# Extra tensor-engine warm-up matmuls before routing, and pinned issue order for the final PSUM-to-SBUF copies

A Trainium2 kernel in Tile, reviewed for correctness before it was run.

## The reference

~~~python
import jax, jax.numpy as jnp
from jax import lax
import numpy as np
D_MODEL = 1024
BATCH = 1
SEQ = 256
DEPTH = 1
N_MIXERS = 2
N_META = 16
POOL_WINDOWS = (2, 4, 8, 16)
POOL_GROUPS = len(POOL_WINDOWS)
POOL_GROUP_DIM = D_MODEL // POOL_GROUPS
MAX_WIN = max(POOL_WINDOWS)
HEAD_DIM = 64
N_HEADS = D_MODEL // HEAD_DIM
ATTN_BLOCK = 128
NEG_INF = -1e30
N_EXPERTS = 32
TOP_K = 4
D_EXPERT = D_MODEL
SWIGLU_LIMIT = 7.0
SWIGLU_ALPHA = 1.702
EXPERT_ROW_BLOCK = 256
DEEPNORM_ALPHA = (2 * DEPTH) ** 0.25
DEEPNORM_BETA = (8 * DEPTH) ** -0.25
LN_EPS = 1e-5
N_POOL_LAYERS = (DEPTH + N_MIXERS - 1) // N_MIXERS
N_FOX_LAYERS = DEPTH // N_MIXERS
kernel_name = 'hybrid_pool_fox_moe_deepnorm'
def layer_norm(x, g, b):
    xf = x.astype(jnp.float32)
    mu = jnp.mean(xf, axis=-1, keepdims=True)
    var = jnp.mean(jnp.square(xf - mu), axis=-1, keepdims=True)
    y = (xf - mu) * lax.rsqrt(var + LN_EPS) * g.astype(jnp.float32) + b.astype(jnp.float32)
    return y.astype(x.dtype)
def pool_mixer(x, pool_w, pool_scale):
    bsz, length, _ = x.shape
    xf = x.astype(jnp.float32)
    cs = jnp.cumsum(jnp.pad(xf, ((0, 0), (MAX_WIN + 1, 0), (0, 0))), axis=1)
    hi = cs[:, MAX_WIN + 1:MAX_WIN + 1 + length]
    pos = jnp.arange(length)
    means = []
    for g, w in enumerate(POOL_WINDOWS):
        sl = slice(g * POOL_GROUP_DIM, (g + 1) * POOL_GROUP_DIM)
        lo = cs[:, MAX_WIN + 1 - w:MAX_WIN + 1 - w + length, sl]
        cnt = jnp.minimum(pos + 1, w).astype(jnp.float32)[None, :, None]
        means.append((hi[..., sl] - lo) / cnt)
    u = jnp.concatenate(means, axis=-1) - xf
    u = u.reshape(bsz, length, POOL_GROUPS, POOL_GROUP_DIM)
    y = jnp.einsum('blgc,gcd->blgd', u, pool_w.astype(jnp.float32))
    y = y.reshape(bsz, length, D_MODEL) * pool_scale.astype(jnp.float32)
    return y.astype(x.dtype)
def fox_mixer(x, w_in, b_f, w_out):
    bsz, length, _ = x.shape
    proj = x @ w_in
    q = proj[..., :D_MODEL]
    k = proj[..., D_MODEL:2 * D_MODEL]
    v = proj[..., 2 * D_MODEL:3 * D_MODEL]
    log_f = jax.nn.log_sigmoid((proj[..., 3 * D_MODEL:] + b_f).astype(jnp.float32))
    pad = ATTN_BLOCK - N_META
    padded_len = pad + length
    n_blocks = padded_len // ATTN_BLOCK
    def to_heads(t):
        t = jnp.pad(t, ((0, 0), (pad, 0), (0, 0)))
        return t.reshape(bsz, padded_len, N_HEADS, HEAD_DIM).transpose(0, 2, 1, 3)
    qh, kh, vh = to_heads(q), to_heads(k), to_heads(v)
    c = jnp.cumsum(jnp.pad(log_f, ((0, 0), (pad, 0), (0, 0))), axis=1).transpose(0, 2, 1)
    key_pos = jnp.arange(padded_len)
    scale = HEAD_DIM ** -0.5
    def attend_block(i):
        start = i * ATTN_BLOCK
        qb = lax.dynamic_slice_in_dim(qh, start, ATTN_BLOCK, axis=2)
        cb = lax.dynamic_slice_in_dim(c, start, ATTN_BLOCK, axis=2)
        q_pos = start + jnp.arange(ATTN_BLOCK)
        logits = jnp.einsum('bhqd,bhkd->bhqk', qb, kh).astype(jnp.float32) * scale
        logits = logits + (cb[..., :, None] - c[..., None, :])
        mask = (key_pos[None, :] <= q_pos[:, None]) & (key_pos[None, :] >= pad)
        logits = jnp.where(mask, logits, NEG_INF)
        p = jax.nn.softmax(logits, axis=-1).astype(vh.dtype)
        return jnp.einsum('bhqk,bhkd->bhqd', p, vh)
    o = lax.map(attend_block, jnp.arange(n_blocks))
    o = o.transpose(1, 0, 3, 2, 4).reshape(bsz, padded_len, D_MODEL)[:, pad:]
    return o @ w_out
def clamped_swiglu(h):
    gate = jnp.minimum(h[..., :D_EXPERT], SWIGLU_LIMIT)
    up = jnp.clip(h[..., D_EXPERT:], -SWIGLU_LIMIT, SWIGLU_LIMIT)
    return gate * jax.nn.sigmoid(SWIGLU_ALPHA * gate) * (up + 1.0)
def moe(x, router_w, router_b, w1, b1, w2, b2):
    bsz, length, d = x.shape
    xt = x.reshape(-1, d)
    n_tok = xt.shape[0]
    logits = (xt @ router_w + router_b).astype(jnp.float32)
    top_v, top_i = lax.top_k(logits, TOP_K)
    gates = jax.nn.softmax(top_v, axis=-1).astype(x.dtype)
    n_copies = n_tok * TOP_K
    flat_e = top_i.reshape(-1)
    flat_tok = jnp.arange(n_copies, dtype=jnp.int32) // TOP_K
    flat_g = gates.reshape(-1)
    order = jnp.argsort(flat_e)
    sorted_e = flat_e[order]
    counts = jnp.bincount(flat_e, length=N_EXPERTS)
    starts = jnp.cumsum(counts) - counts
    padded = (counts + EXPERT_ROW_BLOCK - 1) // EXPERT_ROW_BLOCK * EXPERT_ROW_BLOCK
    pad_ends = jnp.cumsum(padded)
    pad_starts = pad_ends - padded
    dest = pad_starts[sorted_e] + (jnp.arange(n_copies) - starts[sorted_e])
    n_blocks = -(-n_copies // EXPERT_ROW_BLOCK) + N_EXPERTS
    n_rows = n_blocks * EXPERT_ROW_BLOCK
    row_tok = jnp.full((n_rows,), n_tok, jnp.int32).at[dest].set(flat_tok[order])
    row_g = jnp.zeros((n_rows,), x.dtype).at[dest].set(flat_g[order])
    block_e = jnp.minimum(
        jnp.searchsorted(pad_ends, jnp.arange(n_blocks) * EXPERT_ROW_BLOCK, side='right'),
        N_EXPERTS - 1)
    x_ext = jnp.concatenate([xt, jnp.zeros((1, d), xt.dtype)], axis=0)
    def expert_rows(args):
        tok, g, e = args
        h = x_ext[tok] @ w1[e] + b1[e]
        return (clamped_swiglu(h) @ w2[e] + b2[e]) * g[:, None]
    y = lax.map(expert_rows, (row_tok.reshape(n_blocks, EXPERT_ROW_BLOCK),
                              row_g.reshape(n_blocks, EXPERT_ROW_BLOCK), block_e))
    out = jax.ops.segment_sum(y.reshape(n_rows, d), row_tok, num_segments=n_tok + 1)[:n_tok]
    return out.reshape(bsz, length, d)
def setup_inputs(seed: int = 0) -> dict:
    key = jax.random.key(seed)
    ks = jax.random.split(key, 15)
    d, e, f, h = D_MODEL, N_EXPERTS, D_EXPERT, N_HEADS
    nrm = jax.random.normal
    x = nrm(ks[0], (BATCH, SEQ, d), jnp.float32)
    meta_tokens = nrm(ks[1], (N_META, d), jnp.float32)
    pool_w = nrm(ks[2], (N_POOL_LAYERS, POOL_GROUPS, POOL_GROUP_DIM, POOL_GROUP_DIM), jnp.float32) * (POOL_GROUP_DIM ** -0.5 * DEEPNORM_BETA)
    pool_scale = 1.0 + 0.02 * nrm(ks[3], (N_POOL_LAYERS, d), jnp.float32)
    col_scale = jnp.concatenate([jnp.ones((2 * d,), jnp.float32),
                                 jnp.full((d,), DEEPNORM_BETA, jnp.float32),
                                 jnp.ones((h,), jnp.float32)])
    attn_w_in = nrm(ks[4], (N_FOX_LAYERS, d, 3 * d + h), jnp.float32) * (d ** -0.5) * col_scale
    attn_b_f = jax.random.uniform(ks[5], (N_FOX_LAYERS, h), jnp.float32, minval=1.0, maxval=4.0)
    attn_w_out = nrm(ks[6], (N_FOX_LAYERS, d, d), jnp.float32) * (d ** -0.5 * DEEPNORM_BETA)
    ln_g = 1.0 + 0.02 * nrm(ks[7], (DEPTH, 2, d), jnp.float32)
    ln_b = 0.01 * nrm(ks[8], (DEPTH, 2, d), jnp.float32)
    router_w = nrm(ks[9], (DEPTH, d, e), jnp.float32) * (d ** -0.5)
    router_b = 0.01 * nrm(ks[10], (DEPTH, e), jnp.float32)
    w1 = nrm(ks[11], (DEPTH, e, d, 2 * f), jnp.float32) * (d ** -0.5)
    b1 = 0.01 * nrm(ks[12], (DEPTH, e, 2 * f), jnp.float32)
    w2 = nrm(ks[13], (DEPTH, e, f, d), jnp.float32) * (f ** -0.5 * DEEPNORM_BETA)
    b2 = 0.01 * nrm(ks[14], (DEPTH, e, d), jnp.float32)
    return {'x': x, 'meta_tokens': meta_tokens, 'pool_w': pool_w, 'pool_scale': pool_scale,
            'attn_w_in': attn_w_in, 'attn_b_f': attn_b_f, 'attn_w_out': attn_w_out,
            'ln_g': ln_g, 'ln_b': ln_b, 'router_w': router_w, 'router_b': router_b,
            'w1': w1, 'b1': b1, 'w2': w2, 'b2': b2}
def reference(x, meta_tokens, pool_w, pool_scale, attn_w_in, attn_b_f, attn_w_out,
              ln_g, ln_b, router_w, router_b, w1, b1, w2, b2):
    bsz = x.shape[0]
    meta = jnp.broadcast_to(meta_tokens.astype(x.dtype)[None], (bsz, N_META, D_MODEL))
    h = jnp.concatenate([meta, x], axis=1)
    for i in range(DEPTH):
        j = i // N_MIXERS
        if i % N_MIXERS == 0:
            mix = pool_mixer(h, pool_w[j], pool_scale[j])
        else:
            mix = fox_mixer(h, attn_w_in[j], attn_b_f[j], attn_w_out[j])
        h = layer_norm(DEEPNORM_ALPHA * h + mix, ln_g[i, 0], ln_b[i, 0])
        ffn = moe(h, router_w[i], router_b[i], w1[i], b1[i], w2[i], b2[i])
        h = layer_norm(DEEPNORM_ALPHA * h + ffn, ln_g[i, 1], ln_b[i, 1])
    return h[:, N_META:]
_drawn_inputs = setup_inputs
def setup_inputs(seed=0):
    import zlib
    import numpy as np
    out = dict(_drawn_inputs(seed))
    spreads = {}
    factors = {'meta_tokens': 2.838,
     'pool_scale': 3.574,
     'router_b': 3.761,
     'b1': 8.0,
     'b2': 8.0,
     'ln_b': 2.736}
    for name, (base, spread) in spreads.items():
        noise = np.random.default_rng([zlib.crc32(name.encode()), seed]).standard_normal(out[name].shape)
        drawn = base * np.exp(spread * noise) if base else spread * noise
        out[name] = __import__('jax').numpy.asarray(drawn.astype(out[name].dtype))
    for name, factor in factors.items():
        out[name] = (out[name] * factor).astype(out[name].dtype)
    return out
~~~

## The kernel before

This version passed the check below.

~~~python
from contextlib import ExitStack
import concourse.bass as bass
import concourse.tile as tile
from concourse import mybir
from concourse.bass import ds
from concourse.masks import make_identity
from concourse._compat import with_exitstack
F32 = mybir.dt.float32
BF16 = mybir.dt.bfloat16
I32 = mybir.dt.int32
U32 = mybir.dt.uint32
AF = mybir.ActivationFunctionType
ALU = mybir.AluOpType
AX = mybir.AxisListType
P = 128
D = 1024
SEQ = 256
NT = SEQ // P
N_META = 16
WINDOWS = (2, 4, 8, 16)
G = len(WINDOWS)
GD = D // G
E = 32
K = 4
CAP = 64
KC = D // P
LIMIT = 7.0
SWIGLU_ALPHA = 1.702
DN_ALPHA = 2.0 ** 0.25
EPS = 1e-5
W_BUFS = 8
WARM = 4
LEN = N_META + SEQ
AUX = 5 * KC + E + KC * E
@with_exitstack
def moe_trunk(ctx: ExitStack, tc: tile.TileContext, x, pool_w, aux_in, b1_in, w1, w2, b2, out):
    nc = tc.nc
    const = ctx.enter_context(tc.tile_pool(name="const", bufs=1))
    small = ctx.enter_context(tc.tile_pool(name="small", bufs=2))
    mid = ctx.enter_context(tc.tile_pool(name="mid", bufs=2))
    wpool = ctx.enter_context(tc.tile_pool(name="wpool", bufs=W_BUFS))
    psum = ctx.enter_context(tc.tile_pool(name="psum", bufs=1, space=bass.MemoryType.PSUM))
    def bank(tag, bufs):
        return psum.tile([P, 512], F32, tag=tag, name=f"ps_{tag}", bufs=bufs)
    def bank_h():
        return bank("h", 2)
    def bank_t():
        return bank("t", 2)
    def bank_y():
        return bank("y", 1)
    def bank_m():
        return bank("m", 1)
    def bank_o():
        return bank("o", 2)
    ident = const.tile([P, P], F32, name="ident")
    make_identity(nc, ident)
    slots = const.tile([P, CAP], F32, name="slots")
    eids = const.tile([P, E], F32, name="eids")
    ones_f = const.tile([P, P], F32, name="ones_f")
    nc.vector.memset(ones_f, 1.0)
    eps_in = const.tile([P, 1], F32, name="eps_in")
    nc.vector.memset(eps_in, EPS / DN_ALPHA ** 2)
    eps_out = const.tile([P, 1], F32, name="eps_out")
    nc.vector.memset(eps_out, EPS)
    root = const.tile([P, 1], F32, name="root")
    ones_b = const.tile([P, P], BF16, name="ones_b")
    nc.vector.memset(ones_b, 1.0)
    before = const.tile([P, P], BF16, name="before")
    h = const.tile([P, NT, D], F32, name="h")
    b2r = const.tile([E, D], F32, name="b2r")
    aux = const.tile([P, AUX], F32, name="aux")
    b1 = const.tile([P, 2 * KC * E], F32, name="b1")
    psT, g0T, b0T, g1T, b1nT = (aux[:, i * KC:(i + 1) * KC] for i in range(5))
    rb = aux[:, 5 * KC:5 * KC + E]
    rw = aux[:, 5 * KC + E:].rearrange("p (k e) -> p k e", e=E)
    b1T = b1.rearrange("p (c e u) -> p c e u", c=KC, u=2)
    gates = const.tile([P, NT, E], F32, name="gates")
    place = const.tile([P, NT, E], F32, name="place")
    over = const.tile([1, 1], I32, name="over")
    def spread(row, i, p):
        for k in range(4):
            nc.tensor.matmul(p[:, k * P:(k + 1) * P], lhsT=row[:, 4 * i + k:4 * i + k + 1].to_broadcast([P, P]),
                             rhs=ident, start=True, stop=True)
        return p
    def columns():
        return [mid.tile([P, KC // 2, 2 * CAP], F32, tag=f"xg{i}", name=f"xg{i}") for i in range(2)]
    def stats(st, z, i):
        nc.vector.bn_stats(st[:, i, :], z[i])
    def moments(z, mv, st=None):
        if st is None:
            st = small.tile([P, 2, 6], F32, name="ln_st")
            for i in range(2):
                stats(st, z, i)
        nc.vector.bn_aggr(mv, st)
    def rstd(mv, eps):
        v = small.tile([P, NT], F32, name="ln_v")
        y = small.tile([P, NT], F32, name="ln_y")
        a = small.tile([P, NT], F32, name="ln_a")
        nc.scalar.activation(a, mv[:, :, 1], AF.Sqrt, bias=eps)
        nc.vector.tensor_scalar(v, mv[:, :, 1], eps, -0.5, op0=ALU.add, op1=ALU.mult)
        nc.vector.reciprocal(y, a)
        nc.vector.tensor_mul(a, y, y)
        nc.vector.tensor_mul(a, a, v)
        nc.vector.scalar_tensor_tensor(y, a, 1.5, y, op0=ALU.add, op1=ALU.mult)
        return y
    def halves(t):
        return [t[:, i:i + 512] for i in range(0, D, 512)]
    def dispatch(places, d):
        for i, n in ((0, 2), (2, 1)):
            for t in range(NT):
                nc.vector.tensor_tensor(d[:, t, i:i + n], slots.unsqueeze(1).to_broadcast([P, n, CAP]),
                                        places[:, t, 0:n].unsqueeze(2).to_broadcast([P, n, CAP]), op=ALU.is_equal)
    g1_b = const.tile([P, D], F32, name="g1_b")
    b1_b = const.tile([P, D], F32, name="b1_b")
    xg0 = columns()
    d0 = mid.tile([P, NT, 3, CAP], F32, tag="disp", name="d0")
    with tc.tile_pool(name="pro", bufs=1) as pro:
        xT = pro.tile([P, KC, LEN], F32, name="xT")
        zT = xT[:, :, N_META:]
        pw = pro.tile([P, G, 2, GD], F32, name="pw")
        xv = x.rearrange("p (k s) -> p k s", k=KC)
        pv = pool_w.rearrange("p (g c d) -> p g c d", g=G, c=2)
        nc.sync.dma_start(out=aux, in_=aux_in)
        for i in (1, 0):
            nc.sync.dma_start(out=xT[:, 4 * i:4 * i + 4], in_=xv[:, 4 * i:4 * i + 4])
            nc.sync.dma_start(out=pw[:, 2 * i:2 * i + 2], in_=pv[:, 2 * i:2 * i + 2])
        nc.sync.dma_start(out=b1, in_=b1_in)
        nc.scalar.dma_start(out=b2r, in_=b2)
        diff = pro.tile([P, P], F32, name="diff")
        nc.gpsimd.iota(diff, pattern=[[1, P]], base=0, channel_multiplier=-1, allow_small_or_imprecise_dtypes=True)
        nc.gpsimd.iota(slots, pattern=[[1, CAP]], base=0, channel_multiplier=0, allow_small_or_imprecise_dtypes=True)
        nc.gpsimd.iota(eids, pattern=[[1, E]], base=0, channel_multiplier=0, allow_small_or_imprecise_dtypes=True)
        nc.vector.tensor_scalar(before, diff, 0.0, None, op0=ALU.is_gt)
        def warm(n):
            p = bank_t()
            for _ in range(n):
                w = nc.tensor.matmul(p, lhsT=ones_f, rhs=ones_f.unsqueeze(1).to_broadcast([P, 4, P]),
                                     start=True, stop=True)
            return w
        w = warm(WARM)
        nc.scalar.activation(root, eps_in, AF.Sqrt)
        rg = pro.tile([P, KC, 2 * E], F32, name="rg")
        minus = pro.tile([P, P], F32, name="minus")
        nc.vector.memset(minus, -1.0)
        nc.vector.tensor_tensor(rg[:, :, :E], rw, g0T.unsqueeze(2).to_broadcast([P, KC, E]), op=ALU.mult)
        nc.vector.tensor_tensor(rg[:, :, E:], rw, b0T.unsqueeze(2).to_broadcast([P, KC, E]), op=ALU.mult)
        pc = bank_y()
        with tc.issue_after(w.ins):
            for k in range(KC):
                w = nc.tensor.matmul(pc[:, :2 * E], lhsT=minus, rhs=rg[:, k, :], start=(k == 0), stop=(k == KC - 1))
        with tc.issue_after(w.ins):
            warm(2)
        cg = pro.tile([P, 2 * E], F32, name="cg")
        nc.scalar.copy(cg, pc[:, :2 * E])
        psc = pro.tile([P, KC], F32, name="psc")
        for g, wd in enumerate(WINDOWS):
            nc.scalar.mul(psc[:, 2 * g:2 * g + 2], psT[:, 2 * g:2 * g + 2], 1.0 / (wd * DN_ALPHA))
        uT = pro.tile([P, G, 2, SEQ], F32, name="uT")
        def pool(g):
            wd = WINDOWS[g]
            v = xT[:, 2 * g:2 * g + 2]
            n, s = 1, v
            while 2 * n < wd:
                s2 = pro.tile([P, 2, LEN], F32, tag=f"s{n % 3}", name="s2")
                nc.vector.tensor_tensor(s2[:, :, 2 * n - 1:], s[:, :, 2 * n - 1:], s[:, :, n - 1:LEN - n], op=ALU.add)
                s, n = s2, 2 * n
            o, lo = uT[:, g], N_META
            if wd == 2:
                nc.vector.tensor_tensor(o, v[:, :, lo - 1:LEN - 1], v[:, :, lo:], op=ALU.subtract)
            else:
                nc.vector.tensor_tensor(o, s[:, :, lo:], s[:, :, lo - n:LEN - n], op=ALU.add)
                nc.vector.scalar_tensor_tensor(o, v[:, :, lo:], -float(wd), o, op0=ALU.mult, op1=ALU.add)
        def mix(g, p):
            for c2 in range(2):
                for c in range(2):
                    nc.tensor.matmul(p[:, c2 * SEQ:(c2 + 1) * SEQ], lhsT=pw[:, g, c, c2 * P:(c2 + 1) * P],
                                     rhs=uT[:, g, c, :], start=(c == 0), stop=(c == 1))
        def sum_up(g, p):
            for c2 in range(2):
                k = 2 * g + c2
                nc.vector.scalar_tensor_tensor(zT[:, k], p[:, c2 * SEQ:(c2 + 1) * SEQ], psc[:, k:k + 1], zT[:, k],
                                               op0=ALU.mult, op1=ALU.add)
        pz = {g: b() for g, b in ((3, bank_h), (2, bank_h), (1, bank_m), (0, bank_y))}
        for g in (3, 2, 1, 0):
            pool(g)
            mix(g, pz[g])
            if g == 1:
                sum_up(3, pz[3])
        for g in (2, 1, 0):
            sum_up(g, pz[g])
        nc.vector.tensor_sub(cg[:, E:], rb, cg[:, E:])
        zs = [[bank_t() for _ in range(NT)], [bank_o() for _ in range(NT)]]
        mv = pro.tile([P, NT, 2], F32, name="mv")
        sts = [pro.tile([P, 2, 6], F32, name=f"st{t}") for t in range(NT)]
        def turn(i):
            for t in range(NT):
                for k in range(4):
                    nc.tensor.transpose(zs[i][t][:, k * P:(k + 1) * P], zT[:, 4 * i + k, t * P:(t + 1) * P], ident)
                nc.vector.bn_stats(sts[t][:, i, :], zs[i][t])
        turn(1)
        pls = [bank_h() for _ in range(NT)]
        for t in range(NT):
            for k in range(4, KC):
                nc.tensor.matmul(pls[t][:, :E], lhsT=zT[:, k, t * P:(t + 1) * P], rhs=rg[:, k, :E],
                                 start=(k == 4), stop=False)
        turn(0)
        for t in range(NT):
            for k in range(4):
                nc.tensor.matmul(pls[t][:, :E], lhsT=zT[:, k, t * P:(t + 1) * P], rhs=rg[:, k, :E],
                                 start=False, stop=(k == 3))
        for t in range(NT):
            nc.vector.bn_aggr(mv[:, t, :], sts[t])
        rs = rstd(mv, eps_in)
        nmr = pro.tile([P, NT], F32, name="nmr")
        nc.vector.scalar_tensor_tensor(nmr, mv[:, :, 0], -1.0, rs, op0=ALU.mult, op1=ALU.mult)
        logits = pro.tile([P, NT, E], F32, name="logits")
        top_v = pro.tile([P, NT, 8], F32, name="top_v")
        top_i = pro.tile([P, NT, 8], U32, name="top_i")
        top_f = pro.tile([P, NT, 8], F32, name="top_f")
        neg = pro.tile([P, NT], F32, name="neg")
        ex = pro.tile([P, NT, K], F32, name="ex")
        exs = pro.tile([P, NT], F32, name="exs")
        eq = pro.tile([P, NT, K, E], F32, name="eq")
        mask = pro.tile([P, NT, E], F32, name="mask")
        mask_b = pro.tile([P, NT, E], BF16, name="mask_b")
        for t in range(NT):
            nc.vector.scalar_tensor_tensor(logits[:, t, :], cg[:, :E], mv[:, t, 0:1], pls[t][:, :E],
                                           op0=ALU.mult, op1=ALU.add)
            nc.vector.scalar_tensor_tensor(logits[:, t, :], logits[:, t, :], rs[:, t:t + 1], cg[:, E:],
                                           op0=ALU.mult, op1=ALU.add)
        for i in range(2):
            for t in range(NT):
                nc.scalar.activation(h[:, t, i * 512:(i + 1) * 512], zs[i][t], AF.Identity,
                                     scale=rs[:, t:t + 1], bias=nmr[:, t:t + 1])
        def last_row(row, dst):
            for i in range(2):
                nc.scalar.copy(dst[:, i * 512:(i + 1) * 512], spread(row, i, bank_y()))
        last_row(g1T, g1_b)
        for t in range(NT):
            nc.vector.max(top_v[:, t, :], logits[:, t, :])
            nc.vector.max_index(top_i[:, t, :], top_v[:, t, :], logits[:, t, :])
        nc.vector.tensor_copy(top_f, top_i)
        for t in range(NT):
            nc.vector.tensor_tensor(eq[:, t], eids.unsqueeze(1).to_broadcast([P, K, E]),
                                    top_f[:, t, :K].unsqueeze(2).to_broadcast([P, K, E]), op=ALU.is_equal)
            nc.vector.tensor_reduce(mask[:, t, :], eq[:, t].rearrange("p k e -> p e k"), axis=AX.X, op=ALU.add)
        nc.vector.tensor_copy(mask_b, mask)
        pp = bank_m()
        nc.tensor.matmul(pp[:, 0:E], lhsT=before, rhs=mask_b[:, 0, :], start=True, stop=True)
        nc.tensor.matmul(pp[:, E:2 * E], lhsT=before, rhs=mask_b[:, 1, :], start=True, stop=False)
        nc.tensor.matmul(pp[:, E:2 * E], lhsT=ones_b, rhs=mask_b[:, 0, :], start=False, stop=True)
        nc.tensor.matmul(pp[0:1, 2 * E:3 * E], lhsT=ones_b[:, 0:1], rhs=mask_b[:, 0, :], start=True, stop=False)
        nc.tensor.matmul(pp[0:1, 2 * E:3 * E], lhsT=ones_b[:, 0:1], rhs=mask_b[:, 1, :], start=False, stop=True)
        nc.vector.scalar_tensor_tensor(place, pp[:, :2 * E].rearrange("p (t e) -> p t e", t=NT), 1.0, mask,
                                       op0=ALU.add, op1=ALU.mult)
        nc.vector.tensor_scalar_add(place, place, -1.0)
        dispatch(place[:, :, 0:2], d0)
        df = d0.rearrange("p t i s -> p t (i s)")
        for k0 in range(0, KC, 2):
            p = bank_t() if k0 < 4 else bank_o()
            for k in range(2):
                kk = k0 + k
                for t in range(NT):
                    gl = nc.tensor.matmul(p[:, k * P:(k + 1) * P], lhsT=h[:, t, kk * P:(kk + 1) * P],
                                          rhs=df[:, t, :2 * CAP], start=(t == 0), stop=(t == NT - 1))
            for k in range(2):
                kk = k0 + k
                if kk < 4:
                    gx = nc.scalar.activation(xg0[0][:, kk, :], p[:, k * P:(k + 1) * P], AF.Identity,
                                              scale=g0T[:, kk:kk + 1], bias=b0T[:, kk:kk + 1])
                else:
                    nc.vector.tensor_scalar(xg0[1][:, kk - 4, :], p[:, k * P:(k + 1) * P], g0T[:, kk:kk + 1],
                                            b0T[:, kk:kk + 1], op0=ALU.mult, op1=ALU.add)
        nc.vector.tensor_scalar_mul(neg, top_v[:, :, 0], -1.0)
        with tc.issue_after(gx.ins):
            for t in range(NT):
                nc.scalar.activation(ex[:, t, :], top_v[:, t, :K], AF.Exp, bias=neg[:, t:t + 1],
                                     accum_out=exs[:, t:t + 1])
        nc.vector.reciprocal(exs, exs)
        for t in range(NT):
            nc.vector.tensor_scalar_mul(ex[:, t, :], ex[:, t, :], exs[:, t:t + 1])
            nc.vector.tensor_mul(eq[:, t], eq[:, t], ex[:, t, :].unsqueeze(2).to_broadcast([P, K, E]))
            nc.vector.tensor_reduce(gates[:, t, :], eq[:, t].rearrange("p k e -> p e k"), axis=AX.X, op=ALU.add)
        most = small.tile([1, 1], F32, name="most")
        nc.vector.tensor_reduce(most, pp[0:1, 2 * E:3 * E], axis=AX.X, op=ALU.max)
        nc.vector.tensor_copy(over, most)
    def whole_norm():
        for row, op in ((g0T, ALU.mult), (b0T, ALU.add)):
            for i in range(2):
                p = spread(row, i, bank_t())
                for t in range(NT):
                    sl = h[:, t, i * 512:(i + 1) * 512]
                    nc.vector.tensor_tensor(sl, sl, p, op=op)
        last_row(b1nT, b1_b)
    work = ctx.enter_context(tc.tile_pool(name="work", bufs=1))
    acc = work.tile([P, NT, D], F32, name="acc")
    def load_w1(src):
        v = src.rearrange("(i p j) f -> i p j f", p=P, j=2)
        ts = []
        for i in range(KC // 2):
            wt = wpool.tile([P, 2, 2 * D], F32, tag="w", name="w1t")
            nc.sync.dma_start(out=wt, in_=v[i])
            ts.append(wt)
        return lambda k: ts[k // 2][:, k % 2, :]
    def load_w2(src):
        v = src.rearrange("(i p j) f -> i p j f", p=P, j=4)
        ts = []
        for i in range(KC // 4):
            wt = wpool.tile([P, 4, D], F32, tag="w", name="w2t")
            nc.sync.dma_start(out=wt, in_=v[i])
            ts.append(wt)
        return lambda k: ts[k // 4][:, k % 4, :].rearrange("p (c o s) -> p o c s", c=2, o=2)
    def load_w2_halves(src):
        v = src.rearrange("(i p j) f -> i p j f", p=P, j=4)
        ts = []
        for c in range(2):
            wt = wpool.tile([P, KC, 512], F32, tag="w", name="w2h")
            for k in range(0, KC, 2):
                i, j = divmod(k, 4)
                nc.sync.dma_start(out=wt[:, k:k + 2, :], in_=v[i, :, j:j + 2, c * 512:(c + 1) * 512])
            ts.append(wt)
        return ts
    def dispatched(places):
        d = mid.tile([P, NT, 3, CAP], F32, tag="disp", name="disp")
        dispatch(places, d)
        return d.rearrange("p t i s -> p t (i s)")
    def gather(d):
        xg = columns()
        for k0 in range(0, KC, 4):
            p = bank_o() if k0 else bank_m()
            for k in range(4):
                cs = slice((k0 + k) * P, (k0 + k + 1) * P)
                for t in range(NT):
                    nc.tensor.matmul(p[:, k * P:(k + 1) * P], lhsT=h[:, t, cs], rhs=d[:, t, :2 * CAP],
                                     start=(t == 0), stop=(t == NT - 1))
            nc.scalar.copy(xg[k0 // 4].rearrange("p k s -> p (k s)"), p)
        return xg
    def slot_rows(d, gate):
        s = work.tile([P, 2, SEQ], F32, tag="srow", name="srow", bufs=2)
        sg = work.tile([P, 2, 2], F32, tag="sgate", name="sgate", bufs=2)
        p = bank_m()
        for v in range(2):
            for t in range(NT):
                nc.tensor.transpose(p[:, (v * NT + t) * P:(v * NT + t + 1) * P],
                                    d[:, t, v * CAP:v * CAP + P], ident)
        nc.scalar.copy(s.rearrange("p v t -> p (v t)"), p)
        p = bank_m()
        for v in range(2):
            for t in range(NT):
                nc.tensor.matmul(p[:, 2 * v:2 * v + 2], lhsT=d[:, t, v * CAP:v * CAP + P], rhs=gate[:, t, :],
                                 start=(t == 0), stop=(t == NT - 1))
        nc.vector.tensor_copy(sg.rearrange("p v i -> p (v i)"), p[:, :4])
        return s, sg
    def mlp_in(xcols, w1k):
        ph = [bank_h() for _ in range(2)]
        for k in range(KC):
            wk = w1k(k)
            for u in range(2):
                for hf in range(2):
                    last[0] = nc.tensor.matmul(ph[u][hf * CAP:(hf + 1) * CAP], lhsT=xcols(k),
                                               rhs=wk[:, u * D + hf * 512:u * D + (hf + 1) * 512],
                                               start=(k == 0), stop=(k == KC - 1))
        return ph
    def swiglu(ph, bias):
        pre = []
        for u in range(2):
            hs = work.tile([P, 512], F32, tag="hs", name="hs", bufs=3)
            nc.scalar.copy(hs, ph[u])
            pt = bank_t()
            for j in range(4):
                nc.tensor.transpose(pt[:, j * P:(j + 1) * P], hs[:, j * P:(j + 1) * P], ident)
            a = work.tile([P, KC, CAP], F32, tag=f"a{u}", name=f"a{u}", bufs=1)
            nc.vector.tensor_add(a, pt.rearrange("p (c s) -> p c s", s=CAP),
                                 bias[:, :, u].unsqueeze(2).to_broadcast([P, KC, CAP]))
            pre.append(a)
        gate, up = pre
        nc.vector.tensor_scalar_min(gate, gate, LIMIT)
        sig = work.tile([P, KC, CAP], F32, tag="sig", name="sig", bufs=1)
        nc.scalar.activation(sig, gate, AF.Sigmoid, scale=SWIGLU_ALPHA)
        nc.vector.tensor_scalar(up, up, LIMIT, -LIMIT, op0=ALU.min, op1=ALU.max)
        nc.vector.tensor_mul(gate, gate, sig)
        act = work.tile([P, KC, CAP], F32, tag="act", name="act", bufs=2)
        nc.vector.scalar_tensor_tensor(act.rearrange("p c s -> p (c s)"), up.rearrange("p c s -> p (c s)"), 1.0,
                                       gate.rearrange("p c s -> p (c s)"), op0=ALU.add, op1=ALU.mult)
        return act
    def rows_of(o, i):
        r = (o ^ i) * CAP
        return slice(r, r + CAP)
    def out_evac(py, y, cols, sg, i):
        for o in range(2):
            r = rows_of(o, i)
            if o:
                nc.scalar.activation(y[r, o, cols], py[o], AF.Copy, scale=sg[r, o, i:i + 1])
            else:
                nc.vector.tensor_scalar_mul(y[r, o, cols], py[o], sg[r, o, i:i + 1])
    def mlp_out(act, w2k, y, sg, i):
        p = bank_y()
        py = [p[rows_of(o, i)] for o in range(2)]
        for n in range(KC):
            hf, j = divmod(n, 4)
            wk = w2k(n)
            for o in range(2):
                nc.tensor.matmul(py[o], lhsT=act[:, 2 * j + hf, :], rhs=wk[:, o],
                                 start=(n == 0), stop=(n == KC - 1))
        out_evac(py, y, slice(0, 512), sg, i)
    def mlp_out_half(act, wt, y, sg, i, c):
        py = [bank_t()[rows_of(o, i), :256] for o in range(2)]
        for n in range(KC):
            hf, j = divmod(n, 4)
            for o in range(2):
                nc.tensor.matmul(py[o], lhsT=act[:, 2 * j + hf, :], rhs=wt[:, n, o * 256:(o + 1) * 256],
                                 start=(n == 0), stop=(n == KC - 1))
        out_evac(py, y, slice(c * 256, (c + 1) * 256), sg, i)
    def outputs():
        return work.tile([P, 2, 512], F32, tag="y", name="y", bufs=2)
    def combine(y, s):
        for t in range(NT):
            for o in range(2):
                p = bank_o()
                nc.tensor.matmul(p, lhsT=s[:, o, t * P:(t + 1) * P], rhs=y[:, o, :], start=True, stop=True)
                a = acc[:, t, :].rearrange("p (c o s) -> p o c s", c=2, o=2)[:, o]
                nc.vector.tensor_add(a, a, p.rearrange("p (c s) -> p c s", c=2))
    def add_bias():
        p = bank_m()
        for t in range(NT):
            nc.tensor.transpose(p[:E, t * P:(t + 1) * P], gates[:, t, :], ident)
        gT = work.tile([E, SEQ], F32, name="gT")
        nc.scalar.copy(gT, p[:E, :SEQ])
        for t in range(NT):
            for i in range(2):
                p = bank_o()
                sl = slice(i * 512, (i + 1) * 512)
                nc.tensor.matmul(p, lhsT=gT[:, t * P:(t + 1) * P], rhs=b2r[:, sl], start=True, stop=True)
                nc.vector.scalar_tensor_tensor(acc[:, t, sl], h[:, t, sl], DN_ALPHA, p,
                                               op0=ALU.mult, op1=ALU.add)
    def store(z, g, b, sts=(None, None)):
        mv, os = small.tile([P, NT, 2], F32, name="ln_mv"), []
        for t in range(NT):
            moments(z[t], mv[:, t, :], sts[t])
            os.append([o.rearrange("p k s -> p (k s)") for o in columns()])
        rs = rstd(mv, eps_out)
        for t in range(NT):
            for i in range(2):
                nc.vector.scalar_tensor_tensor(os[t][i], z[t][i], mv[:, t, 0:1], halves(g)[i],
                                               op0=ALU.subtract, op1=ALU.mult)
        for t in range(NT):
            for i in range(2):
                nc.vector.scalar_tensor_tensor(os[t][i], os[t][i], rs[:, t:t + 1], halves(b)[i],
                                               op0=ALU.mult, op1=ALU.add)
                nc.sync.dma_start(out=out[t * P:(t + 1) * P, i * 512:(i + 1) * 512], in_=os[t][i])
    def overflow():
        with tc.For_i(0, E, 1) as e:
            pe = work.tile([P, NT, 2], F32, tag="pe", name="pe", bufs=2)
            ge = work.tile([P, NT, 2], F32, tag="ge", name="ge", bufs=2)
            be = work.tile([P, KC, 1, 2], F32, tag="be", name="be", bufs=2)
            nc.vector.tensor_copy(pe[:, :, 0:1], place[:, :, ds(e, 1)])
            nc.vector.tensor_scalar_add(pe[:, :, 1:2], place[:, :, ds(e, 1)], -float(CAP))
            for i in range(2):
                nc.vector.tensor_copy(ge[:, :, i:i + 1], gates[:, :, ds(e, 1)])
            nc.vector.tensor_copy(be, b1T[:, :, ds(e, 1), :])
            w1k = load_w1(w1[ds(e, 1)].rearrange("e d f -> (e d) f"))
            w2k = load_w2(w2[ds(e, 1)].rearrange("e d f -> (e d) f"))
            for c in range(1, SEQ // CAP, 2):
                nc.vector.tensor_scalar_add(pe, pe, -float(CAP if c == 1 else 2 * CAP))
                d = dispatched(pe)
                xg = gather(d)
                s, sg = slot_rows(d, ge)
                y = outputs()
                for i in range(2):
                    ph = mlp_in(lambda k: xg[k // 4][:, k % 4, i * CAP:(i + 1) * CAP], w1k)
                    mlp_out(swiglu(ph, be[:, :, 0, :]), w2k, y, sg, i)
                combine(y, s)
    pairs, acts, w2s, last = {}, {}, {}, [None]
    def prepare(pair):
        d = dispatched(place[:, :, 2 * pair:2 * pair + 2])
        pairs[pair] = d, gather(d)
    def finish(e):
        pair, i = divmod(e, 2)
        if e == 0:
            with tc.issue_after(first):
                pairs[0] = *slot_rows(df, gates[:, :, 0:2]), outputs()
        elif i == 0:
            pairs[pair] = *slot_rows(pairs[pair][0], gates[:, :, e:e + 2]), outputs()
        s, sg, y = pairs[pair]
        mlp_out(acts[e], w2s[e], y, sg, i)
    pairs[0] = df, xg0
    first = None
    for e in range(E):
        pair, i = divmod(e, 2)
        w1k = load_w1(w1[e])
        if e:
            w2s[e - 1] = load_w2(w2[e - 1])
        if i == 0:
            xg = pairs[pair][1]
        ph = mlp_in(lambda k: xg[k // 4][:, k % 4, i * CAP:(i + 1) * CAP], w1k)
        if e == 0:
            first = last[0].ins
            with tc.issue_after(first):
                whole_norm()
                add_bias()
        else:
            finish(e - 1)
        acts[e] = swiglu(ph, b1T[:, :, e, :])
        if e == E - 1:
            nc.scalar.activation(root, acts[e][:, 0, 0:1], AF.Sqrt, scale=0.0, bias=eps_out)
        if i and e + 1 < E:
            prepare(pair + 1)
        if e >= 2 and i == 0:
            s, _, y = pairs[pair - 1]
            combine(y, s)
    wts = load_w2_halves(w2[E - 1])
    z = [[bank_h() for _ in range(2)], [bank_o() for _ in range(2)]]
    sts = [small.tile([P, 2, 6], F32, name="ln_st") for _ in range(NT)]
    for t in range(NT):
        for c in range(2):
            nc.tensor.matmul(z[t][c], lhsT=ident, rhs=acc[:, t, c * 512:(c + 1) * 512], start=True, stop=False)
    s, sg, y = pairs[E // 2 - 1]
    for c in range(2):
        mlp_out_half(acts[E - 1], wts[c], y, sg, 1, c)
        for t in range(NT):
            for o in range(2):
                nc.tensor.matmul(z[t][c][:, o * 256:(o + 1) * 256], lhsT=s[:, o, t * P:(t + 1) * P],
                                 rhs=y[:, o, c * 256:(c + 1) * 256], start=False, stop=(o == 1))
            stats(sts[t], z[t], c)
    store(z, g1_b, b1_b, sts)
    for t in range(NT):
        for b in range(2):
            nc.scalar.copy(acc[:, t, b * 512:(b + 1) * 512], z[t][b])
    n_over = nc.values_load(over[0:1, 0:1], min_val=0, max_val=SEQ)
    with tc.If(n_over > CAP):
        overflow()
        store([halves(acc[:, t, :]) for t in range(NT)], g1_b, b1_b)
def kernel(**inputs):
    import numpy as np
    import concourse.bacc as bacc
    from concourse.bass_utils import run_bass_kernel_spmd
    f = {n: np.asarray(a) for n, a in inputs.items()}
    pw = f["pool_w"].reshape(G, 2, P, GD).transpose(2, 0, 1, 3).reshape(P, -1)
    b1t = f["b1"].reshape(E, 2, 2, 4, P).transpose(4, 3, 2, 0, 1).reshape(P, -1)
    aux = [f["pool_scale"].reshape(KC, P).T, f["ln_g"].reshape(2, KC, P)[0].T, f["ln_b"].reshape(2, KC, P)[0].T,
           f["ln_g"].reshape(2, KC, P)[1].T, f["ln_b"].reshape(2, KC, P)[1].T,
           np.broadcast_to(f["router_b"].reshape(1, E), (P, E)),
           f["router_w"].reshape(KC, P, E).transpose(1, 0, 2).reshape(P, -1)]
    x = np.concatenate([f["meta_tokens"], f["x"].reshape(SEQ, D)])
    laid = {
        "x": x.T.reshape(KC, P, LEN).transpose(1, 0, 2).reshape(P, -1),
        "pool_w": pw,
        "aux": np.concatenate(aux, axis=1),
        "b1": b1t,
        "w1": f["w1"].reshape(E, KC // 2, 2, P, 2 * D).transpose(0, 1, 3, 2, 4).reshape(E, D, 2 * D),
        "w2": f["w2"].reshape(E, KC // 4, 4, P, D).transpose(0, 1, 3, 2, 4).reshape(E, D, D),
        "b2": f["b2"].reshape(E, D),
    }
    nc = bacc.Bacc("TRN2", target_bir_lowering=False, num_devices=1)
    arrays, args = {}, []
    for name, a in laid.items():
        a = np.ascontiguousarray(a)
        arrays[f"in_{name}"] = a
        args.append(nc.dram_tensor(f"in_{name}", a.shape, mybir.dt.from_np(a.dtype), kind="ExternalInput").ap())
    args.append(nc.dram_tensor("out", (SEQ, D), F32, kind="ExternalOutput").ap())
    with tile.TileContext(nc) as tc:
        moe_trunk(tc, *args)
    r = run_bass_kernel_spmd(nc, [arrays], core_ids=[0])
    return r.results[0]["out"].reshape(1, SEQ, D)
~~~

## The change

The change keeps the tensor engine busy while the vector engine picks the top experts, by issuing three throwaway matmuls into the `m` bank behind the last matmul of `spread`. `warm` now takes its bank from the caller, so the same helper serves both places. At the end, the copies of `z` into `acc`, which only the overflow path needs, are queued on the scalar engine behind the square root of the final layer norm. The root therefore no longer waits behind copies that the common path does not use.

~~~diff
--- before.py
+++ after.py
@@ -78,10 +78,10 @@
     place = const.tile([P, NT, E], F32, name="place")
     over = const.tile([1, 1], I32, name="over")
     def spread(row, i, p):
         for k in range(4):
-            nc.tensor.matmul(p[:, k * P:(k + 1) * P], lhsT=row[:, 4 * i + k:4 * i + k + 1].to_broadcast([P, P]),
-                             rhs=ident, start=True, stop=True)
+            spread.last = nc.tensor.matmul(p[:, k * P:(k + 1) * P], rhs=ident, start=True, stop=True,
+                                           lhsT=row[:, 4 * i + k:4 * i + k + 1].to_broadcast([P, P]))
         return p
     def columns():
         return [mid.tile([P, KC // 2, 2 * CAP], F32, tag=f"xg{i}", name=f"xg{i}") for i in range(2)]
     def stats(st, z, i):
@@ -95,9 +95,9 @@
     def rstd(mv, eps):
         v = small.tile([P, NT], F32, name="ln_v")
         y = small.tile([P, NT], F32, name="ln_y")
         a = small.tile([P, NT], F32, name="ln_a")
-        nc.scalar.activation(a, mv[:, :, 1], AF.Sqrt, bias=eps)
+        rstd.root = nc.scalar.activation(a, mv[:, :, 1], AF.Sqrt, bias=eps)
         nc.vector.tensor_scalar(v, mv[:, :, 1], eps, -0.5, op0=ALU.add, op1=ALU.mult)
         nc.vector.reciprocal(y, a)
         nc.vector.tensor_mul(a, y, y)
         nc.vector.tensor_mul(a, a, v)
@@ -130,15 +130,14 @@
         nc.gpsimd.iota(diff, pattern=[[1, P]], base=0, channel_multiplier=-1, allow_small_or_imprecise_dtypes=True)
         nc.gpsimd.iota(slots, pattern=[[1, CAP]], base=0, channel_multiplier=0, allow_small_or_imprecise_dtypes=True)
         nc.gpsimd.iota(eids, pattern=[[1, E]], base=0, channel_multiplier=0, allow_small_or_imprecise_dtypes=True)
         nc.vector.tensor_scalar(before, diff, 0.0, None, op0=ALU.is_gt)
-        def warm(n):
-            p = bank_t()
+        def warm(n, p):
             for _ in range(n):
                 w = nc.tensor.matmul(p, lhsT=ones_f, rhs=ones_f.unsqueeze(1).to_broadcast([P, 4, P]),
                                      start=True, stop=True)
             return w
-        w = warm(WARM)
+        w = warm(WARM, bank_t())
         nc.scalar.activation(root, eps_in, AF.Sqrt)
         rg = pro.tile([P, KC, 2 * E], F32, name="rg")
         minus = pro.tile([P, P], F32, name="minus")
         nc.vector.memset(minus, -1.0)
@@ -148,9 +147,9 @@
         with tc.issue_after(w.ins):
             for k in range(KC):
                 w = nc.tensor.matmul(pc[:, :2 * E], lhsT=minus, rhs=rg[:, k, :], start=(k == 0), stop=(k == KC - 1))
         with tc.issue_after(w.ins):
-            warm(2)
+            warm(2, bank_t())
         cg = pro.tile([P, 2 * E], F32, name="cg")
         nc.scalar.copy(cg, pc[:, :2 * E])
         psc = pro.tile([P, KC], F32, name="psc")
         for g, wd in enumerate(WINDOWS):
@@ -235,8 +234,10 @@
         def last_row(row, dst):
             for i in range(2):
                 nc.scalar.copy(dst[:, i * 512:(i + 1) * 512], spread(row, i, bank_y()))
         last_row(g1T, g1_b)
+        with tc.issue_after(spread.last.ins):
+            warm(3, bank_m())
         for t in range(NT):
             nc.vector.max(top_v[:, t, :], logits[:, t, :])
             nc.vector.max_index(top_i[:, t, :], top_v[:, t, :], logits[:, t, :])
         nc.vector.tensor_copy(top_f, top_i)
@@ -522,11 +523,12 @@
                 nc.tensor.matmul(z[t][c][:, o * 256:(o + 1) * 256], lhsT=s[:, o, t * P:(t + 1) * P],
                                  rhs=y[:, o, c * 256:(c + 1) * 256], start=False, stop=(o == 1))
             stats(sts[t], z[t], c)
     store(z, g1_b, b1_b, sts)
-    for t in range(NT):
-        for b in range(2):
-            nc.scalar.copy(acc[:, t, b * 512:(b + 1) * 512], z[t][b])
+    with tc.issue_after(rstd.root.ins):
+        for t in range(NT):
+            for c in range(2):
+                nc.scalar.copy(acc[:, t, c * 512:(c + 1) * 512], z[t][c])
     n_over = nc.values_load(over[0:1, 0:1], min_val=0, max_val=SEQ)
     with tc.If(n_over > CAP):
         overflow()
         store([halves(acc[:, t, :]) for t in range(NT)], g1_b, b1_b)
~~~

## The check

The check is the build for the chip, then a run in the instruction-level simulator with its race detector on. The run must end, and the outputs must be finite and agree with the reference within bounds. The ways it can end:

A. it passes
B. a data race: two accesses to the same memory (SBUF, PSUM or DRAM) that nothing orders, a PSUM bank conflict among them
C. a semaphore race: a wait that different increments can meet, or an increment or clear that is not ordered with a wait and can change what the wait sees
D. deadlock or hang: instructions wait on each other for ever, whether the build finds the cycle, the simulator stops, or the run times out
E. NaN or inf turns up in an output or on the way
F. wrong values: finite, but they differ from the reference by more than the check allows
G. a read of memory that was never written or still holds another tile's data, or an access out of bounds
H. the build refuses the kernel: no space, an operand or instruction that the hardware rules do not allow, or a check of the builder such as low-precision accumulation
I. the chip stops the program with an error

## The review, before the run

The arithmetic of real results does not change. The edit adds three dummy matmuls, two scheduling edges and two function attributes.

**Python level.**
- `spread.last = nc.tensor.matmul(...)` and `rstd.root = nc.scalar.activation(...)` set attributes on nested functions through their own closure names, which is legal.
- Both are set before use: `last_row(g1T, g1_b)` calls `spread` just before `spread.last.ins`. `store(z, g1_b, b1_b, sts)` calls `rstd` just before `rstd.root.ins`, and the later `store` inside the `If` is traced afterwards.
- `.ins` on a matmul and on an activation is already used (`w.ins`, `gx.ins`).
- The reordered keywords in `spread` keep the same operands.
- Both older calls, `warm(WARM, bank_t())` and `warm(2, bank_t())`, still take one `t` tile each, in the same order.

**Bank `m` (one slot), the place that deserves the least trust.** First writes now run `pz[1]`, warm tile, `pp`.
- `pz[1]` is written by `mix(1, ...)` and last read by `sum_up(1, ...)`. The warm tile gets its slot only after that read.
- The warm matmuls also follow `spread.last`. That needs the second `bank_y` tile, hence the first `nc.scalar.copy` into `g1_b`, hence `pz[0]` released by `sum_up(0, ...)`. None of these depends on `pp` or on anything routed from it, so no cycle forms.
- `pp` waits for the warm tile, whose only accessor is the tensor engine. A tile written but never read and then reused by the same engine already occurs: the earlier warm tiles in `t` give way to the `zs[0]` transposes.
- The other tags keep their order and counts: 2 + 2 + 1 + 1 + 2 = 8 banks.

**PSUM bits and values.** Each warm matmul writes all 512 columns with `start=True, stop=True`, giving 128.0. The `pp` groups each begin with `start=True`, so nothing is added onto the 128s. The accumulating groups are issued one after the other: the `E:2 * E` pair closes before the row-0 pair opens. Reads touch only `pp[:, :2 * E]` and `pp[0:1, 2 * E:3 * E]`, all written.

**Warm operands.** `ones_f` is a constant set by `memset` early. The moving operand shape `[P, 4, P]` into `[P, 512]` is the form already used.

**Final copies.** `nc.scalar.copy(acc[...], z[t][c])` reads finished accumulators. `acc` was last read by the identity matmuls that seed `z`, and Tile tracks that write-after-read. The new edge places the copies after the `Sqrt` on the same engine. `Sqrt` needs `mv`, which comes from `bn_aggr` over `sts`, and neither needs the copies, so there is no cycle. The slices `c * 512:(c + 1) * 512` over `c` in 0..1 still cover the whole row, as `b` did.

**ScalarE against VectorE on one `z` bank.** The store's `scalar_tensor_tensor` and the copy both read `z[t][c]`. The Trainium skill's PSUM page says even two readers on one bank and quadrant collide. Tile serialises same-bank pairs within a tensor, so the pair is ordered. The earlier version is also evidence: if readers were unordered, its copy of `z[0][0]` became ready together with `stats(sts[0], z[0], 0)`, and it passed. The new edge adds order and removes none.

**Overflow path.** It reads `acc` after the copies through tracked dependencies. Its `bank_h` and `bank_o` tiles wait for the release of `z`, as before.

**Edges as synchronisation.** `issue_after` adds a no-sync edge to work on the same engine. Neither use relies on it for data, because all data dependencies remain tracked by tile accesses.

**Numerics.** Router, gates, MLP and norm formulas are untouched.

Chances: A 94%, B 2%, C 0.5%, D 2%, E 0.2%, F 0.5%, G 0.3%, H 0.4%, I 0.1%.

Forecast: A

## The result

The version passed the check. It also gave the right result on a Trainium2 chip.

## An earlier try

An earlier version of this change deadlocked:

~~~text
DeadlockException: Deadlock detected!
Tile ps_o_4264 (needed by I-4214, BassTileLoopBlock from kernel.py::453) is waiting for a slot of tag 'o' of pool 'psum' (bufs=2); all of that tag's slots are held by ps_o_4107, ps_o_4108.
If the tiles on a line above must be live at the same time, raise bufs= for their tag or give some of them another tag.
  line 562, in kernel: with tile.TileContext(nc) as tc:
~~~

From that version to this one:

~~~diff
--- before.py
+++ after.py
@@ -96,7 +96,7 @@
         v = small.tile([P, NT], F32, name="ln_v")
         y = small.tile([P, NT], F32, name="ln_y")
         a = small.tile([P, NT], F32, name="ln_a")
-        nc.scalar.activation(a, mv[:, :, 1], AF.Sqrt, bias=eps)
+        rstd.root = nc.scalar.activation(a, mv[:, :, 1], AF.Sqrt, bias=eps)
         nc.vector.tensor_scalar(v, mv[:, :, 1], eps, -0.5, op0=ALU.add, op1=ALU.mult)
         nc.vector.reciprocal(y, a)
         nc.vector.tensor_mul(a, y, y)
@@ -524,11 +524,12 @@
                                  rhs=y[:, o, c * 256:(c + 1) * 256], start=False, stop=(o == 1))
             stats(sts[t], z[t], c)
     store(z, g1_b, b1_b, sts)
+    with tc.issue_after(rstd.root.ins):
+        for t in range(NT):
+            for c in range(2):
+                nc.scalar.copy(acc[:, t, c * 512:(c + 1) * 512], z[t][c])
     n_over = nc.values_load(over[0:1, 0:1], min_val=0, max_val=SEQ)
     with tc.If(n_over > CAP):
-        for t in range(NT):
-            for c in range(2):
-                nc.scalar.copy(acc[:, t, c * 512:(c + 1) * 512], z[t][c])
         overflow()
         store([halves(acc[:, t, :]) for t in range(NT)], g1_b, b1_b)
 def kernel(**inputs):
~~~

## Why

**Where the copies stand is the riskiest place, and the earlier try decides it.** `z = [[bank_h() for _ in range(2)], [bank_o() for _ in range(2)]]` takes both `h` slots and both `o` slots. A slot comes free only when all accessors of its tile are done.

In code order, the `z` tiles are first written by the identity matmuls and then read by `stats` and `store`. In this version the copies into `acc` read them last, and all of this stands before `with tc.If(n_over > CAP):`. Inside the `If`, `overflow()` opens the loop `with tc.For_i(0, E, 1) as e:`, whose body asks for new `o` tiles in `gather` and `combine`. The holder therefore finishes before the block that wants its slots.

The earlier try had the same four copies as the first lines inside the `If`, still ahead of the loop. It ended with the loop's `ps_o_4264` "waiting for a slot of tag 'o'" while `ps_o_4107, ps_o_4108` held both. The two consecutive numbers fit the two `bank_o()` calls of the `z` line, the last `o` tiles made before the `If`; that is a reading of the numbers.

So the waiter was the loop inside the `If`, and the holders were tiles made outside it whose last reader was inside. Code order alone did not free the slots in time. An `If` is scheduled as one discrete unit, which fits a release that came only after the unit, but the message does not show the scheduler's step.

The try also held the warm-up change, since the second diff does not touch it. That diff does two things: it moves the copies and adds the edge to `rstd.root`. The version before the change had the copies outside without that edge (and without the new warm matmuls) and passed. The placement is therefore the likely cure of the deadlock, and the edge only sets ScalarE order.

**The edge itself.** `with tc.issue_after(rstd.root.ins):` puts the copies behind the `Sqrt`. The `Sqrt` reads `mv`, which comes from `bn_aggr` over `sts`. Both depend on the old `acc` through the identity matmuls that seed `z`, but neither needs the copies. The copies' write to `acc` follows its last read, by the identity matmuls, as a tracked dependency.

**The single `m` slot.** First writes run `pz[1]`, the warm tile, `pp`. The warm tile waits for `sum_up(1, ...)` and for `spread.last`, and `pp` waits for the warm tile. `spread.last` needs only `g1T`, `ident` and the turnover of the `y` bank, nothing derived from `pp`, so the chain ends.

**Values in that bank.** The warm matmuls leave 128.0 in all 512 columns. Each group in `pp` opens with `start=True` and closes before the next opens, so the leftovers are overwritten wherever `pp` is written, and only those places are read. Had the throwaway matmuls been written into `pp` itself, between the `E:2 * E` pair, their own `start=True` would have cleared the bits and left 128.0 in place of the first partial sum (not run).

**Not settled.** No run separates the three warm matmuls from the rest. Nothing shows whether they, or the edge, save time. Nothing shows whether the inputs made `n_over` exceed `CAP`, so the overflow body was built but may not have run. The deadlock message does not list `h`, although `z` took both `h` slots too.

## On a chip

A Trainium2 run is shown with the right result, so for the inputs used the pass carried over. Still open is the overflow branch if `n_over` stayed within `CAP`, and whether the warm matmuls hold the array clock up; the clock gate described in the Trainium skill's "TensorE: Matmul & The Clock Gate" is the reason to expect a gain, but no timing is shown.

## The review in hindsight

The forecast was right. The deciding steps were following the `m` slot through `pz[1]`, the warm tile and `pp`, and checking that neither new edge waits on something that waits for it.

One line was thin: "Its `bank_h` and `bank_o` tiles wait for the release of `z`, as before." For `o`, that is the wait on which the earlier try hung. Here the wait can end because every accessor of `z` stands before the `If`, and the review did not say so. The code shows it: the four `nc.scalar.copy` calls come above `n_over = nc.values_load(...)`. Naming that placement as the reason would have answered the deadlock question for those two tags.

The passing of the earlier kernel was offered as evidence that the two readers of a `z` bank are ordered. Taken alone it shows only that no conflict was reported; the ordering of same-bank pairs within a tensor is the firmer ground.

## What to carry to other kernels

When work that only a rare branch needs is moved into a conditional block, list the tiles it reads and their tags. If those tiles hold every slot of a tag that a loop in the same block also needs, the build can deadlock even though the reads come first in code, as the earlier try did. Keep the last access to such tiles outside the block, and use an issue-order edge if the only aim is to get it off the critical path. When filler matmuls borrow a PSUM bank, trace who had the slot before and after, and check that every later accumulation group in that bank either begins with `start=True` or writes only columns whose bits are still clear from a `start=True` issued after the filler, and that no other group is open in the bank on the quadrants it writes when a group begins with `start=True`.
